# A change to a kernel

A Trainium2 kernel in raw Bass for eight cores. Each change is traced through the code before it is run; then its result is given, and at the end why.

## The inputs

From the reference program:

~~~python
D_MODEL = 1024
BATCH = 4
SEQ = 4096
DEPTH = 4
DEC_BATCH = 8
DEC_SEQ = 32
PAST_LEN = 1024
CHUNK = 64
N_MIXERS = 2
N_SGU_LAYERS = (DEPTH + 1) // 2
N_CONV_LAYERS = DEPTH // 2
SGU_CHUNK = 128
SGU_HEADS = 4
D_SGU_FFN = 6 * D_MODEL
D_SGU = D_SGU_FFN // 2
SGU_HEAD_DIM = D_SGU // SGU_HEADS
CONV_WIDTH = 31
CONV_STATE = CONV_WIDTH - 1
D_FF = -(-8 * D_MODEL // (3 * 256)) * 256
RMS_EPS = 1e-6
LN_EPS = 1e-5
kernel_name = "streaming_gmlp_conformer_conv_hybrid"
def setup_inputs(seed: int = 0) -> dict:
    key = jax.random.key(seed)
    ks = jax.random.split(key, 32)
    f32 = jnp.float32
    def nrm(k, shape, scale):
        return jax.random.normal(k, shape, f32) * scale
    def gain(k, shape):
        return 1.0 + 0.02 * jax.random.normal(k, shape, f32)
    return {
        "x_prompt": nrm(ks[0], (BATCH, SEQ, D_MODEL), 1.0),
        "x_sample": nrm(ks[1], (DEC_BATCH, DEC_SEQ, D_MODEL), 1.0),
        "state_conv": nrm(ks[2], (N_CONV_LAYERS, DEC_BATCH, CONV_STATE, D_MODEL), 0.5),
        "norm_mix_g": gain(ks[3], (DEPTH, D_MODEL)),
        "norm_ffn_g": gain(ks[4], (DEPTH, D_MODEL)),
        "norm_final_g": gain(ks[5], (D_MODEL,)),
        "sgu_w_in": nrm(ks[6], (N_SGU_LAYERS, D_MODEL, D_SGU_FFN), D_MODEL ** -0.5),
        "sgu_b_in": nrm(ks[7], (N_SGU_LAYERS, D_SGU_FFN), 0.02),
        "sgu_ln_g": gain(ks[8], (N_SGU_LAYERS, D_SGU)),
        "sgu_ln_b": nrm(ks[9], (N_SGU_LAYERS, D_SGU), 0.02),
        "sgu_w_s": nrm(ks[10], (N_SGU_LAYERS, SGU_HEADS, SGU_CHUNK, SGU_CHUNK), 0.5 * SGU_CHUNK ** -0.5),
        "sgu_b_s": gain(ks[11], (N_SGU_LAYERS, SGU_HEADS, SGU_CHUNK)),
        "sgu_w_out": nrm(ks[12], (N_SGU_LAYERS, D_SGU, D_MODEL), D_SGU ** -0.5),
        "sgu_b_out": nrm(ks[13], (N_SGU_LAYERS, D_MODEL), 0.02),
        "conv_w_pw1": nrm(ks[14], (N_CONV_LAYERS, D_MODEL, 2 * D_MODEL), D_MODEL ** -0.5),
        "conv_b_pw1": nrm(ks[15], (N_CONV_LAYERS, 2 * D_MODEL), 0.02),
        "conv_w_dw": nrm(ks[16], (N_CONV_LAYERS, CONV_WIDTH, D_MODEL), CONV_WIDTH ** -0.5),
        "conv_b_dw": nrm(ks[17], (N_CONV_LAYERS, D_MODEL), 0.02),
        "conv_ln_g": gain(ks[18], (N_CONV_LAYERS, D_MODEL)),
        "conv_ln_b": nrm(ks[19], (N_CONV_LAYERS, D_MODEL), 0.02),
        "conv_w_pw2": nrm(ks[20], (N_CONV_LAYERS, D_MODEL, D_MODEL), D_MODEL ** -0.5),
        "conv_b_pw2": nrm(ks[21], (N_CONV_LAYERS, D_MODEL), 0.02),
        "ffn_w_gate": nrm(ks[22], (DEPTH, D_MODEL, D_FF), D_MODEL ** -0.5),
        "ffn_w_up": nrm(ks[23], (DEPTH, D_MODEL, D_FF), D_MODEL ** -0.5),
        "ffn_w_down": nrm(ks[24], (DEPTH, D_FF, D_MODEL), D_FF ** -0.5),
    }
~~~

## The kernel

This version passes the check below. Parts that the changes do not touch are left out, as marked.

~~~python
import numpy as np
from contextlib import ExitStack
import concourse.bass as bass
import concourse.mybir as mybir
from concourse.bass_utils import run_bass_kernel_spmd
F32 = mybir.dt.float32
BF16 = mybir.dt.bfloat16
AF = mybir.ActivationFunctionType
ALU = mybir.AluOpType
NCORES = 8
D = 1024
KC = 8
DEPTH = 4
DSGU = 3072
DFF = 2816
ST_COLS = [(0, 1152), (1152, 1088)]
T_ALL = 2240
MAIN1 = 1024
OWN = [(0, 2080), (2080, 4096)]
NT = [264, 288]
NO = [256, 280]
NTW = 9
# ... lines 23 to 27 left out
NUG = 8
# ... lines 29 to 35 left out
PP_COLS = _off
class Nothing:
    def then_inc(self, sem, n):
        return self
# ... lines 40 to 59 left out
    def wait_ge(self, sem, value):
        if self.raw is not None and self.seen.get(sem.name, 0) < value:
            self.seen[sem.name] = value
            self.raw.wait_ge(sem, value)
# ... lines 64 to 69 left out
    def tick(self, key):
        self.n += self.step
        self.value[key] = self.n
        return self.sem, self.step
    def at(self, key):
        return self.sem, self.value.get(key, 0)
    def last(self):
        return self.sem, self.n
def build_program():
    nc = bass.Bass("TRN2", target_bir_lowering=False)
    def din(name, shape):
        return nc.dram_tensor(name, list(shape), F32, kind="ExternalInput").ap()
    def dout(name, shape):
        return nc.dram_tensor(name, list(shape), F32, kind="ExternalOutput").ap()
    xT = din("xT", [128, KC, T_ALL])
    flag_d = din("flag", [128, 1])
    pastT = din("pastT", [128, 2, KC * 4, 8])
    pp_d = din("pp", [128, PP_COLS])
    mask_d = din("mask", [128, 128])
    same_d = din("same", [128, 128])
# ... lines 90 to 102 left out
    yT = dout("yT", [128, KC, 2112])
    convT = dout("convT", [128, 2, 2, KC, 30])
    vout = dout("vout", [2, 32, DSGU])
    d_in = nc.dram_tensor("glu_by_phase", [KC, 128, 4, max(NT)], BF16, kind="Internal").ap()
    d_out = nc.dram_tensor("conv_by_phase", [KC, 4, 128, max(NO)], F32, kind="Internal").ap()
    with ExitStack() as es:
        def sb(name, shape, dt):
            return es.enter_context(nc.sbuf_tensor(name, list(shape), dt))
        xA = sb("xA", [128, KC, 1152], F32)
        hA = sb("hA", [128, KC, 1152], BF16)
        BIG = sb("BIG", [128, 30720], BF16)
        AUX = sb("AUX", [128, 15872], BF16)
        RING = sb("RING", [128, NSLOT, SLOT], BF16)
        SQ = sb("SQ", [128, 2, KC, 384], BF16)
        FT = sb("FT", [128, 6, 384], F32)
        WSF = sb("WSF", [128, 4, 128], F32)
        WSM = sb("WSM", [128, 4, 128], BF16)
# ... lines 120 to 123 left out
        ONES = sb("ONES", [128, 128], BF16)
        PPS = sb("PPS", [128, PP_COLS], F32)
# ... lines 126 to 132 left out
        ps = es.enter_context(nc.psum_tensor("ps", [128, 8, 512], F32))
        VS = SQ[:].rearrange("p a k n -> p (a k n)")[:, 0:2 * DSGU].bitcast(F32)
        VN = BIG[:, 0:10 * DSGU].rearrange("p (c n) -> p c n", n=DSGU)
        A_ = BIG[:, 0:22 * 1152].rearrange("p (c n) -> p c n", n=1152)
        GST = [BIG[:, 0:KC * 4 * n].rearrange("p (c r n) -> p c r n", c=KC, r=4) for n in NT]
# ... lines 138 to 140 left out
        CC = [BIG[:, 9216:9216 + 2 * KC * 4 * n].bitcast(F32).rearrange("p (c n) -> p c n", c=KC) for n in NO]
        SQE = BIG[:, 27136:27136 + 3 * 1120].rearrange("p (c n) -> p c n", n=1120)
        SQL = SQ[:].rearrange("p a k n -> p (a k n)")[:, 0:5 * 1120].rearrange("p (c n) -> p c n", n=1120)
        YS = [AUX[:, 0:6144].bitcast(F32).rearrange("p (c n) -> p c n", n=384),
              AUX[:, 6144:12288].bitcast(F32).rearrange("p (c n) -> p c n", n=384),
              BIG[:, 0:6144].bitcast(F32).rearrange("p (c n) -> p c n", n=384)]
        UG = AUX[:, 0:NUG * 1152].rearrange("p (c n) -> p c n", n=1152)
        BV = AUX[:, 9216:9216 + 2 * DSGU].bitcast(F32)
        CB = BV.rearrange("p (c n) -> p c n", n=128)
        VT = AUX[:, 0:3 * 1024].bitcast(F32).rearrange("p (c n) -> p c n", n=512)
        GB = FT[:, 0:3, :].rearrange("p a n -> p (a n)")[:, 0:1024].rearrange("p (c n) -> p c n", n=512)
        RSB = WSF[:].rearrange("p h i -> p (h i)")
        CO = AUX[:, 0:4480].bitcast(F32).rearrange("p (b g n) -> p b g n", b=2, g=4)
        TW = AUX[:, 4480:4480 + NTW * 1152].rearrange("p (b d m) -> p b d m", b=NTW, d=9)
# ... lines 155 to 162 left out
        def count(name, step=1):
            return Count(nc, es, name, step)
        c_mm = count("mm_done")
        c_sq = count("squares")
        c_ln = count("log_ms")
        c_rstd = count("rstd")
        c_vg = count("v_gelu")
        c_ug = count("u_gelu")
        c_rs = count("rowsum_copied")
# ... lines 172 to 175 left out
        c_lna = count("ln_scalars_act")
        c_hc = count("conv_h")
        c_cst = count("constants")
        c_wsm = count("ws_masked")
        c_vb = count("v_biased")
        c_h = count("h")
# ... lines 182 to 191 left out
        c_gated = count("u_gated")
        c_padz = count("pad_zeroed")
        c_flag = count("glu_flagged")
        c_cs = count("conv_bf16")
# ... lines 196 to 210 stand in the diff
        d_bs = count("d_bs", 16)
        d_bv = [count("d_bv%d" % i, 16) for i in range(6)]
        d_gb = [count("d_gb0", 16), count("d_gb1", 16)]
        d_v = count("d_vout", 16)
# ... lines 215 to 221 stand in the diff
        load_no = {}
        load_parts = {}
        last_group = {}
        def bank(key):
            return group_no[key] % 8
        def tiles_of(st):
            T = ST_COLS[st][1]
# ... lines 229 to 263 left out
            SGU_ORDER.append(("wo", _hd))
        def wo_order(hd):
# ... lines 266 to 271 stand in the diff
            kind, layer = site
            if kind == "m":
                return ("f", layer)
            return ("m", layer + 1) if layer + 1 < DEPTH else ("z", DEPTH)
        def conv_cols(st, tt):
            first = ([0, 64, 160], [0, 96, 192])[st]
            return first[tt], (first + [NO[st]])[tt + 1] - first[tt]
# ... lines 279 to 284 left out
        LN_MEAN, LN_RSTD = (0, 1, 4), (2, 3, 5)
        def wait_x(e, st, site, m, tt):
            kind, layer = site
            if kind == "f":
                e.wait_ge(*c_x.at(("mix", st, layer, m, tt)))
# ... lines 290 to 296 stand in the diff
            if g - 8 in freed_by:
                e.wait_ge(*freed_by[g - 8])
            return g % 8
        def free_bank(key, where):
            freed_by[group_no[key]] = where
        def wait_weights(e, key, group):
            last_group[key] = group
            if key not in load_no:
                return None
            s = load_no[key] % NSLOT
            e.wait_ge(*d_ring[s].at(key))
            return s
        def pe_stats(e, st, site, tiles, tt):
            c0, n = tiles[tt]
            key = ("norm", st, site, tt)
            b = wait_bank(e, key)
            for kc in range(KC):
                e.wait_ge(*c_sq.at((st, site, tt, kc)))
                mm = e.matmul(ps[:, b, 0:n], lhsT=ONES[:, :], rhs=SQ[:, tt % 2, kc, 0:n],
                              start=(kc == 0), stop=(kc == KC - 1))
            mm.then_inc(*c_mm.tick(key))
        def ring_view(s, off, kc, n):
            return RING[:, s or 0, off:off + kc * n].rearrange("p (k n) -> p k n", n=n)
        def pe_sgu(e, st, layer, t_v, tiles):
# ... lines 321 to 341 stand in the diff
                elif what == "mix":
                    pe_mix(e, st, l, idx, tiles, chunks)
                else:
                    for m, tt in wo_order(idx):
                        if idx == 3 and tt > 0 and m == 3:
                            pe_stats(e, st, ("f", layer), tiles, tt - 1)
                        pe_wo(e, st, l, idx, tiles, m, tt)
        def pe_rowsum(e, st, l):
            key = ("rs", st, l)
            b = wait_bank(e, key)
            for hd in range(4):
                e.wait_ge(*c_wsm.at((st, l, hd)))
                mm = e.matmul(ps[:, b, hd * 128:(hd + 1) * 128], lhsT=ONES[:, :], rhs=WSM[:, hd, :],
                              start=True, stop=True)
            mm.then_inc(*c_mm.tick(key))
        def pe_u(e, st, l, dc, tiles):
            for tt, (c0, n) in enumerate(tiles):
# ... lines 359 to 363 left out
                for kc in range(KC):
                    mm = e.matmul(ps[:, b, 0:n], lhsT=w[:, kc, off:off + 128], rhs=hA[:, kc, c0:c0 + n],
                                  start=(kc == 0), stop=(kc == KC - 1))
                mm.then_inc(*c_mm.tick(key))
        def pe_mix(e, st, l, dc, tiles, chunks):
            hd = dc // 6
            for tt, (c0, n) in enumerate(tiles):
                key = ("mix", st, l, dc, tt)
                b = wait_bank(e, key)
                for off, ci, rows, i0, w in mix_parts(st, c0, n):
                    e.wait_ge(*c_vn.at((st, l, ci)))
                    mm = e.matmul(ps[:, b, off:off + w], lhsT=VN[0:rows, ci, dc * 128:(dc + 1) * 128],
                                  rhs=WSM[0:rows, hd, i0:i0 + w], start=True, stop=True)
                mm.then_inc(*c_mm.tick(key))
        def pe_wo(e, st, l, hd, tiles, m, tt):
# ... lines 379 to 384 left out
            for kc in range(6):
                dc = hd * 6 + kc
                e.wait_ge(*c_gated.at((st, l, dc, tt)))
                mm = e.matmul(ps[:, b, 0:n], lhsT=w[:, kc, off:off + 128], rhs=UG[:, dc % NUG, c0:c0 + n],
# ... lines 389 to 437 left out
        def pe_pw2(e, st, l, m, tt, kc, b, c0, n):
# ... lines 439 to 443 left out
            mm = e.matmul(ps[:, b, 0:n], lhsT=w[:, kc, off:off + 128], rhs=hA[:, kc, c0:c0 + n],
# ... lines 445 to 447 left out
        def pe_ln(e, st, l, tt, q, kc, b):
            t0, k = conv_cols(st, tt)
# ... lines 450 to 455 left out
            mm = e.matmul(ps[:, b, 0:4 * k].rearrange("p (q n) -> p q n", q=4), lhsT=ONES[:, :],
# ... lines 457 to 460 left out
        def pe_ffn(e, st, layer, tiles):
            site = ("f", layer)
            for mb in range(11):
                for tt, (c0, n) in enumerate(tiles):
                    for j in range(2):
                        if mb == 0 and tt == 0 and j == 1:
                            pe_stats(e, st, site, tiles, 2)
                        for half in range(2):
# ... lines 469 to 472 left out
                            for kc in range(KC):
                                e.wait_ge(*c_h.at((st, site, tt, kc)))
                                mm = e.matmul(ps[:, b, 0:n], lhsT=w[:, kc, j * 128:(j + 1) * 128],
                                              rhs=hA[:, kc, c0:c0 + n], start=(kc == 0), stop=(kc == KC - 1))
                            mm.then_inc(*c_mm.tick(key))
            for m, tt in DOWN_ORDER:
# ... lines 479 to 485 left out
                for kc in range(22):
                    e.wait_ge(*c_glu.at(("a", st, layer, kc, tt)))
                    mm = e.matmul(ps[:, b, 0:n], lhsT=w[:, kc, :], rhs=A_[:, kc, c0:c0 + n],
                                  start=(kc == 0), stop=(kc == 21))
                mm.then_inc(*c_mm.tick(key))
        def prog_pe(e):
# ... lines 492 to 499 stand in the diff
                        pe_sgu(e, st, layer, t_a, t_b)
                    else:
                        pe_conv(e, st, layer, t_a, t_b)
                    pe_ffn(e, st, layer, t_f)
                pe_stats(e, st, ("z", DEPTH), t_final, 2)
        def act_square(e, st, site, tiles, tt, kc):
            c0, n = tiles[tt]
            if tt == 2:
                e.wait_ge(*c_mm.at(("norm", st, site, 0)))
            wait_x(e, st, site, kc, tt)
            e.activation(out=SQ[:, tt % 2, kc, 0:n], in_=xA[:, kc, c0:c0 + n],
                         func=AF.Square).then_inc(*c_sq.tick((st, site, tt, kc)))
        def act_rstd(e, st, site, tiles, tt):
            c0, n = tiles[tt]
            key = ("norm", st, site, tt)
            e.wait_ge(*c_mm.at(key))
            if tt == 2:
                e.wait_ge(*c_rstd.at((st, site, 0)))
                e.wait_ge(*c_h.at((st, site, 0, KC - 1)))
            e.activation(out=FT[:, tt % 2, 0:n], in_=ps[:, bank(key), 0:n], func=AF.Ln, scale=1.0 / D,
                         bias=EPS[:, 0:1]).then_inc(*c_ln.tick((st, site, tt)))
            free_bank(key, c_ln.at((st, site, tt)))
            e.wait_ge(*c_ln.at((st, site, tt)))
            e.activation(out=FT[:, 2 + tt % 2, 0:n], in_=FT[:, tt % 2, 0:n], func=AF.Exp,
                         scale=-0.5).then_inc(*c_rstd.tick((st, site, tt)))
        def act_norm_by_tile(e, st, site, tiles, first=0, end=3):
            for tt in range(first, end):
                for kc in range(KC):
                    if tt > 0 and kc == 3:
                        act_rstd(e, st, site, tiles, tt - 1)
                    act_square(e, st, site, tiles, tt, kc)
            if end == 3:
                act_rstd(e, st, site, tiles, 2)
        def act_sgu(e, st, layer, t_v, tiles):
            l = layer // 2
            chunks = chunks_of(t_v, st)
# ... lines 536 to 557 stand in the diff
                             bias=EPS[0:rows, 1:2]).then_inc(*c_vln.tick((st, l, g)))
                e.wait_ge(*c_vln.at((st, l, g)))
                e.activation(out=SC[0:rows, 2, g0:g1], in_=SC[0:rows, 0, g0:g1], func=AF.Exp,
                             scale=-0.5).then_inc(*c_vrs.tick((st, l, g)))
            for dc in range(24):
                for tt, (c0, n) in enumerate(tiles):
                    key = ("u", st, l, dc, tt)
                    e.wait_ge(*c_mm.at(key))
                    if dc < NUG:
                        e.wait_ge(*c_vg.at(("v", st, l, 5, chunks[-1][0])))
                    else:
                        e.wait_ge(*c_mm.at(("wo", st, l, (dc - NUG) // 6, KC - 1, tt)))
                    e.activation(out=UG[:, dc % NUG, c0:c0 + n], in_=ps[:, bank(key), 0:n], func=AF.Gelu_apprx_tanh,
                                 bias=pcol("binu", l * 24 + dc)).then_inc(*c_ug.tick(key))
                    free_bank(key, c_ug.at(key))
            if st == 1:
                e.wait_ge(*d_v.at(l))
            act_norm_by_tile(e, st, ("f", layer), tiles)
        def act_conv(e, st, layer, tiles_c1, tiles):
            l = layer // 2
# ... lines 578 to 583 stand in the diff
                             func=AF.Copy).then_inc(*c_past.tick(("sample", st, l)))
            for m2 in range(4):
                for tt, (c0, n) in enumerate(tiles_c1):
                    for j in range(2):
                        m = m2 * 2 + j
                        key = ("pw1", st, l, m, tt, 1)
                        e.wait_ge(*c_mm.at(key))
# ... lines 591 to 593 left out
                        free_bank(key, c_gate.at(key))
            for gi in range(32):
                key = ("conv", st, l, gi)
                e.wait_ge(*c_mm.at(key))
                if gi >= 8:
                    e.wait_ge(*d_cw[gi // 4 % 2].at((st, l, gi // 4 - 2)))
# ... lines 600 to 617 stand in the diff
            act_norm_by_tile(e, st, ("f", layer), tiles, 1, 3)
        def wait_conv_out(e, st, l, kc):
            e.wait_ge(*d_co[kc % 2].at((st, l, kc)))
        def act_conv_square(e, st, l, kc):
            wait_conv_out(e, st, l, kc)
            e.activation(out=squares_of(kc)[:, 0:4 * NO[st]], in_=CC[st][:, kc, :],
                         func=AF.Square).then_inc(*c_sq.tick((st, ("ln", l), kc)))
        def act_ln_mean(e, st, l, tt):
            t0, k = conv_cols(st, tt)
            n = 4 * k
            key = ("ln", st, l, tt, 0)
            mean, rstd = FT[:, LN_MEAN[tt], 0:n], FT[:, LN_RSTD[tt], 0:n]
# ... lines 630 to 635 left out
        def act_ln_rstd(e, st, l, tt):
            t0, k = conv_cols(st, tt)
            rstd = FT[:, LN_RSTD[tt], 0:4 * k]
            e.wait_ge(*c_lnd.at((st, l, tt, "var")))
            e.activation(out=rstd, in_=rstd, func=AF.Ln, bias=EPS[:, 1:2]).then_inc(
                *c_lna.tick((st, l, tt, "log")))
            e.wait_ge(*c_lna.at((st, l, tt, "log")))
            e.activation(out=rstd, in_=rstd, func=AF.Exp, scale=-0.5).then_inc(
                *c_lna.tick((st, l, tt, "rstd")))
        def act_silu(e, st, l, tiles, tt):
            c0, n = tiles[tt]
            for kc in range(KC):
                e.wait_ge(*c_lnm.at((st, l, tt, kc)))
                for col, w, t0 in out_parts(st, tt, c0, n):
                    h = e.activation(out=hA[:, kc, col:col + w].rearrange("p (t q) -> p q t", q=4),
                                     in_=CC[st][:, kc, :].rearrange("p (q n) -> p q n", q=4)[:, :, t0:t0 + w // 4],
                                     func=AF.Silu, scale=pcol("clng", l * 8 + kc), bias=pcol("clnb", l * 8 + kc))
                h.then_inc(*c_hc.tick((st, l, kc, tt)))
        def act_ffn(e, st, layer, tiles):
# ... lines 655 to 670 left out
            act_rstd(e, st, site, tiles, 0)
            for kc in range(KC - 2):
                act_square(e, st, site, tiles, 2, kc)
            act_square(e, st, site, tiles, 1, 7)
            act_rstd(e, st, site, tiles, 1)
            act_square(e, st, site, tiles, 2, 6)
# ... lines 677 to 694 stand in the diff
                        act_sgu(e, st, layer, t_a, t_b)
                    else:
# ... lines 697 to 699 left out
        def dve_h(e, st, site, tiles, tt, kcs):
            kind, layer = site
            c0, n = tiles[tt]
            e.wait_ge(*c_rstd.at((st, site, tt)))
            if kind == "z" and st == 1:
                e.wait_ge(*d_cst[0].at(1))
                e.wait_ge(*d_cst[1].at(1))
            for kc in kcs:
                wait_x(e, st, site, kc, tt)
                e.scalar_tensor_tensor(
                    out=YS[tt][:, kc, 0:n] if kind == "z" else hA[:, kc, c0:c0 + n], in0=xA[:, kc, c0:c0 + n],
                    scalar=pcol(GAIN[kind], (layer % DEPTH) * KC + kc), in1=FT[:, 2 + tt % 2, 0:n],
                    op0=ALU.mult, op1=ALU.mult).then_inc(*c_h.tick((st, site, tt, kc)))
        def dve_sgu_first(e, st, l):
            e.wait_ge(*d_ws.at((st, l)))
            e.wait_ge(*d_const[1].at("mask"))
            if (st, l) != (0, 0):
                e.wait_ge(*c_mm.at(("mix", st if l else 0, 1 - l, 23, 2)))
            for hd in range(4):
                e.tensor_tensor(out=WSM[:, hd, :], in0=WSF[:, hd, :], in1=MASK[:],
                                op=ALU.mult).then_inc(*c_wsm.tick((st, l, hd)))
# ... lines 721 to 732 stand in the diff
                e.wait_ge(*d_bv[nb].at((st, l)))
                if g >= 3:
                    nb0, _, ci0 = groups[g - 3][0:3]
                    e.wait_ge(*c_vg.at(("v", st, l, nb0, ci0)))
                e.tensor_tensor(out=VT[0:rows, g % 3, :], in0=ps[0:rows, bank(key), :],
                                in1=BV[0:rows, nb * 512:(nb + 1) * 512], op=ALU.add).then_inc(*c_vb.tick(key))
# ... lines 739 to 744 stand in the diff
                e.wait_ge(*c_vrs.at((st, l, g)))
                e.scalar_tensor_tensor(out=SC[0:rows, 3, g0:g1], in0=MV[0:rows, g0:g1, 0], scalar=-1.0,
                                       in1=SC[0:rows, 2, g0:g1], op0=ALU.mult, op1=ALU.mult).then_inc(
                                           *c_vsc.tick((st, l, g, "shift")))
            for (ci, cc0, rows, tt) in chunks:
                e.wait_ge(*c_vsc.at((st, l, 0 if rows == 128 else 1, "shift")))
                e.tensor_scalar(out=VN[0:rows, ci, :], in0=VN[0:rows, ci, :] if ci < 9 else VS[0:32, :],
                                scalar1=SC[0:rows, 2, ci:ci + 1], scalar2=SC[0:rows, 3, ci:ci + 1],
                                op0=ALU.mult, op1=ALU.add).then_inc(*c_vn.tick((st, l, ci)))
# ... lines 754 to 795 left out
        def dve_v_stats(e, st, l, group):
            nb, i, ci, cc0, rows, tt = group
# ... lines 798 to 840 left out
        def dve_conv(e, st, layer, tiles_c1, tiles):
# ... lines 842 to 846 left out
            for m2 in range(4):
                for tt, (c0, n) in enumerate(tiles_c1):
                    for j in range(2):
# ... lines 850 to 856 left out
                        t0 = (c0 - 96) // 4 if st == 0 else 8 + c0 // 4
# ... lines 858 to 861 left out
                        if n > nm:
# ... lines 863 to 876 left out
                            last = e.scalar_tensor_tensor(
                                out=CST[:, m, 30:62], in0=ps[:, b, nm:nm + 32], scalar=pcol("bpw1", l * 16 + m),
                                in1=FT[:, f, nm:nm + 32], op0=ALU.add, op1=ALU.mult)
                        last.then_inc(*c_glu.tick(c_glu.n + 1))
                        c_glu.value[("pd", st, l, m, tt)] = c_glu.n
                        if n > nm:
                            c_glu.value[("pds", st, l, m)] = c_glu.n
# ... lines 884 to 889 stand in the diff
                        if st == 0 and tt == 2:
                            e.wait_ge(*c_glu.at(("pd", st, l, m, tt)))
                            e.tensor_copy(out=TAIL[:, l, 4 * m:4 * m + 4, :],
                                          in_=GST[st][:, m, :, 256:264]).then_inc(*c_tail.tick((st, l, m)))
                        if c_glu.n - glu0 <= NTW:
                            dve_conv_weights(e, st, l, c_glu.n - glu0 - 1)
            for gi in range(32):
                if gi + NTW < 32:
                    dve_conv_weights(e, st, l, gi + NTW)
                if gi % 4 == 3 and gi >= 11:
                    dve_conv_copy(e, st, l, gi // 4 - 2)
            dve_conv_copy(e, st, l, KC - 2)
            dve_conv_copy(e, st, l, KC - 1)
# ... lines 903 to 917 stand in the diff
                dve_h(e, st, ("f", layer), tiles, tt - 1, range(KC))
            dve_h(e, st, ("f", layer), tiles, 2, range(KC))
        def dve_conv_weights(e, st, l, gi):
            e.wait_ge(*d_wt.at((st, l)))
            if gi >= NTW:
                e.wait_ge(*c_mm.at(("conv", st, l, gi - NTW)))
# ... lines 924 to 941 left out
        def dve_ln_var(e, st, l, tt):
            t0, k = conv_cols(st, tt)
# ... lines 944 to 951 left out
        def dve_ln_sub(e, st, l, tt, kcs):
            t0, k = conv_cols(st, tt)
            mean = FT[:, LN_MEAN[tt], 0:4 * k].rearrange("p (q n) -> p q n", q=4)
            for kc in kcs:
                c = CC[st][:, kc, :].rearrange("p (q n) -> p q n", q=4)[:, :, t0:t0 + k]
                e.wait_ge(*c_sq.at((st, ("ln", l), kc)))
                e.wait_ge(*c_cs.at((st, l, kc)))
                e.wait_ge(*c_lna.at((st, l, tt, "mean")))
                e.tensor_tensor(out=c, in0=c, in1=mean, op=ALU.subtract).then_inc(*c_lns.tick((st, l, tt, kc)))
        def dve_ln_mul(e, st, l, tt, kcs):
            t0, k = conv_cols(st, tt)
# ... lines 963 to 972 stand in the diff
            for mb in range(11):
                for tt, (c0, n) in enumerate(tiles):
                    for j in range(2):
                        mc = mb * 2 + j
                        key = ("gu", st, layer, mc, tt, 1)
                        e.wait_ge(*c_mm.at(key))
# ... lines 979 to 1003 left out
            if layer == DEPTH - 1:
                e.wait_ge(*c_mm.at(("dn", st, layer, KC - 1, 2)))
            dve_h(e, st, site, tiles, 2, range(KC))
        def prog_dve(e):
            e.memset(ONES[:], 1.0)
            e.memset(EPS[:, 0:1], RMS_EPS)
            e.memset(EPS[:, 1:2], LN_EPS).then_inc(*c_cst.tick("ones"))
# ... lines 1011 to 1022 stand in the diff
                        dve_sgu(e, st, layer, t_a, t_b)
# ... lines 1024 to 1026 left out
        def ring_load(e, key, parts):
# ... lines 1028 to 1030 left out
            if r >= NSLOT:
                before = [k for k, i in load_no.items() if i == r - NSLOT][0]
                e.wait_ge(*c_mm.at(last_group.get(before)))
            off = 0
            for src in parts:
                k, n = src.shape
# ... lines 1037 to 1051 stand in the diff
                    l = layer // 2
                    if layer % 2 == 0:
                        for nb in range(6):
                            ring_load(e, ("wv", st, l, nb), [w_in[l, :, DSGU + nb * 512:DSGU + (nb + 1) * 512]])
# ... lines 1056 to 1062 left out
                    else:
                        if st + l > 0:
                            e.wait_ge(*c_tw.at((st if l else 0, 1 - l, 31)))
                        e.dma_start(out=WT[:], in_=wt_d[l]).then_inc(*d_wt.tick((st, l)))
                        for m2 in range(4):
                            ring_load(e, ("wp1", st, l, m2), [w_pw1[l, :, m2 * 256:(m2 + 1) * 256],
                                                              w_pw1[l, :, D + m2 * 256:D + (m2 + 1) * 256]])
# ... lines 1070 to 1077 stand in the diff
                        ring_load(e, ("wd", st, layer, m), [w_down[layer, :, m * 128:(m + 1) * 128]])
        def sp_sgu(e, st, l):
            layer = 2 * l
            first = (st, l) == (0, 0)
            ps_, pl_ = (st, 0) if l else (0, 1)
            if first:
                e.wait_ge(*c_cst.at("same"))
# ... lines 1085 to 1101 left out
            if st == 1:
# ... lines 1103 to 1112 left out
                e.dma_start(out=vout[l], in_=VS[0:32, :]).then_inc(*d_v.tick(l))
        def sp_bias(e, st, l, nb):
# ... lines 1115 to 1136 stand in the diff
            e.wait_ge(*d_cw[kc % 2].at((st, l, kc)))
            if kc >= 2:
                e.wait_ge(*d_co[kc % 2].at((st, l, kc - 2)))
            e.dma_start(out=CC[st][:, kc, :].rearrange("p (q n) -> p q n", q=4),
                        in_=d_out[kc, :, :, 0:NO[st]].rearrange("g (c q) n -> (g c) q n", q=4)).then_inc(
                            *d_co[kc % 2].tick((st, l, kc)))
        def sp_glu(e, st, l, kc):
            for tt in range(3):
                e.wait_ge(*c_glu.at(("pd", st, l, kc, tt)))
            e.wait_ge(*c_flag.at((st, l, kc, 0)))
            e.wait_ge(*c_padz.at((st, l)))
            e.wait_ge(*c_past.at(("prompt", st, l)))
# ... lines 1149 to 1159 stand in the diff
            e.dma_start(out=XT[st][:, kc, :, :],
# ... lines 1161 to 1191 stand in the diff
        for prog in programs:
            prog(Engine(None, ""))
# ... lines 1194 to 1220 left out
def kernel(x_prompt, x_sample, state_conv, norm_mix_g, norm_ffn_g, norm_final_g,
# ... lines 1222 to 1226 left out
    pp = np.zeros((128, PP_COLS), np.float32)
# ... lines 1228 to 1246 left out
    same = np.repeat(np.repeat(np.eye(32, dtype=np.float32), 4, axis=1), 4, axis=0)
# ... lines 1248 to 1276 left out
        xT = np.ascontiguousarray(cols.reshape(T_ALL, 8, 128).transpose(2, 1, 0))
# ... lines 1278 to 1308 left out
~~~

## The check

Each version is built for the chip and then run in the instruction-level simulator with its race detector on. The run must end, and the outputs must be finite and agree with the reference within bounds. A version can fail by a data race, a semaphore race, a deadlock, NaN or inf, wrong values, a read of memory that it has not written, or a refusal by the build. The simulator fills memory that was never written with NaN and refuses most reads of bytes that still belong to an earlier tile. The race detector takes semaphore waits and drains, with what follows from them, as order. Queue order serves between TensorE's matmuls and transposes, except in the row-tile case below; on another engine it does not order a compute instruction's write after an earlier compute instruction's read, whatever the distance. It also counts as data races, when nothing orders them, two engines on one PSUM bank and 32-partition quadrant, reads included; two matmuls from different row tiles of one tiling mode into one bank and quadrant; and two Pool instructions in which different Q7 cores both read or both write the same 16 partitions, the cores being counted from each operand's start partition. A wait on an engine's compute instruction covers its earlier compute instructions. Most reads of SBUF or PSUM bytes last written under another tensor's name are refused, padding included.

## Change 1, to the kernel above

~~~diff
--- before.py
+++ after.py
@@ -196,15 +196,14 @@
         c_tw = count("conv_weights")
         c_lnd = count("ln_scalars_dve")
         c_lns = count("ln_sub")
-        c_lnp = count("ln_sub_pool")
         c_lnm = count("ln_mul")
         d_const = [count("d_const%d" % i, 16) for i in range(5)]
-        d_x = {(tt, kc): count("d_x%d_%d" % (tt, kc), 16) for tt in range(3) for kc in range(KC)}
-        d_y = {(tt, kc): count("d_y%d_%d" % (tt, kc), 16) for tt in range(3) for kc in range(KC)}
+        d_x = {(tt, a): count("d_x%d_%d" % (tt, a), 16) for tt in range(3) for a in range(2)}
+        d_y = {(tt, a): count("d_y%d_%d" % (tt, a), 16) for tt in range(3) for a in range(2)}
         d_ring = [count("d_ring%d" % i, 16) for i in range(NSLOT)]
         d_wt = count("d_wt", 16)
         d_xi = [count("d_xi%d" % i, 16) for i in range(2)]
-        d_gi = count("d_glu_out", 16)
+        d_gi = [count("d_glu_out%d" % i, 16) for i in range(2)]
         d_cw = [count("d_conv_out%d" % i, 16) for i in range(2)]
         d_co = [count("d_co%d" % i, 16) for i in range(2)]
         d_ws = count("d_ws", 16)
@@ -215,7 +214,7 @@
         d_cst = [count("d_cst0", 16), count("d_cst1", 16)]
         every = [c_mm, c_sq, c_ln, c_rstd, c_vg, c_ug, c_rs, c_gate, c_past, c_tail, c_cc, c_lna,
                  c_hc, c_cst, c_wsm, c_vb, c_vln, c_vrs, c_h, c_glu, c_x, c_vst, c_vsc, c_vn, c_vs, c_cb, c_mixf,
-                 c_gated, c_padz, c_flag, c_cs, c_tw, c_lnd, c_lns, c_lnp, c_lnm, d_ws, d_bs, d_v, d_wt, d_gi] + d_cw + d_bv + d_xi + d_co \
+                 c_gated, c_padz, c_flag, c_cs, c_tw, c_lnd, c_lns, c_lnm, d_ws, d_bs, d_v, d_wt] + d_gi + d_cw + d_bv + d_xi + d_co \
             + d_const + d_ring + d_gb + d_cst + list(d_x.values()) + list(d_y.values())
         group_no = {}
         freed_by = {}
@@ -266,6 +265,13 @@
             if hd < 3:
                 return [(m, tt) for m in range(KC) for tt in range(3)]
             return [(m, tt) for tt in range(3) for m in range(KC)]
+        def v_order(l, chunks):
+            out = []
+            first = 2 if l == 0 else 0
+            for tt in range(3 if first else 0):
+                here = [c for c in chunks if c[3] == tt]
+                out += [(nb, nb * len(here) + i) + c for nb in range(first) for i, c in enumerate(here)]
+            return out + [(nb, i) + c for nb in range(first, 6) for i, c in enumerate(chunks)]
         def v_groups(st, chunks):
             return [(0, 0, 8, 128), (1, 8, 10, 32)] if st == 1 else [(0, chunks[0][0], 9, 128)]
         def next_site(site):
@@ -290,7 +296,7 @@
             elif layer > 0:
                 e.wait_ge(*c_x.at(("ffn", st, layer - 1, m, tt)))
             else:
-                e.wait_ge(*d_x[tt, m].at(st))
+                e.wait_ge(*d_x[tt, m // 4].at(st))
         def wait_bank(e, key):
             g = len(group_no)
             group_no[key] = g
@@ -321,21 +327,24 @@
             l = layer // 2
             site = ("m", layer)
             chunks = chunks_of(t_v, st)
-            for nb in range(6):
-                for i, (ci, cc0, rows, tt) in enumerate(chunks):
-                    if nb == 0 and i == 2:
-                        pe_stats(e, st, site, t_v, 2)
-                    key = ("v", st, l, nb, ci)
-                    b = wait_bank(e, key)
-                    s = wait_weights(e, ("wv", st, l, nb), key)
-                    wv = ring_view(s, 0, 8, 512)
-                    for kc in range(KC):
-                        e.wait_ge(*c_h.at((st, site, tt, kc)))
-                        mm = e.matmul(ps[0:rows, b, :], lhsT=hA[:, kc, cc0:cc0 + rows], rhs=wv[:, kc, :],
-                                      start=(kc == 0), stop=(kc == KC - 1))
-                    mm.then_inc(*c_mm.tick(key))
-                    if nb == 1 and i == 0:
-                        pe_rowsum(e, st, l)
+            if l == 0:
+                pe_stats(e, st, site, t_v, 0)
+            for nb, i, ci, cc0, rows, tt in v_order(l, chunks):
+                if l == 1 and nb == 0 and i == 2:
+                    pe_stats(e, st, site, t_v, 2)
+                key = ("v", st, l, nb, ci)
+                b = wait_bank(e, key)
+                s = wait_weights(e, ("wv", st, l, nb), key)
+                wv = ring_view(s, 0, 8, 512)
+                for kc in range(KC):
+                    e.wait_ge(*c_h.at((st, site, tt, kc)))
+                    mm = e.matmul(ps[0:rows, b, :], lhsT=hA[:, kc, cc0:cc0 + rows], rhs=wv[:, kc, :],
+                                  start=(kc == 0), stop=(kc == KC - 1))
+                mm.then_inc(*c_mm.tick(key))
+                if l == 0 and nb < 2 and tt < 2 and i == 3:
+                    pe_stats(e, st, site, t_v, tt + 1)
+                if nb == 2 and i == 0:
+                    pe_rowsum(e, st, l)
             for what, idx in SGU_ORDER:
                 if what == "u":
                     pe_u(e, st, l, idx, tiles)
@@ -492,8 +501,6 @@
             e.wait_ge(*c_cst.at("ones"))
             for st in range(NST):
                 plan, t_final = tiles_of(st)
-                pe_stats(e, st, ("m", 0), plan[0][0], 0)
-                pe_stats(e, st, ("m", 0), plan[0][0], 1)
                 for layer in range(DEPTH):
                     t_a, t_b, t_f = plan[layer]
                     if layer % 2 == 0:
@@ -536,22 +543,30 @@
             if (st, l) == (1, 0):
                 for c in d_y.values():
                     e.wait_ge(*c.at(0))
-            for nb in range(6):
-                for i, (ci, cc0, rows, tt) in enumerate(chunks):
-                    key = ("v", st, l, nb, ci)
-                    if ci < 9:
-                        dst = VN[0:rows, ci, nb * 512:(nb + 1) * 512]
-                    else:
-                        dst = VS[0:32, nb * 512:(nb + 1) * 512]
-                    e.wait_ge(*c_vb.at(key))
-                    e.activation(out=dst, in_=VT[0:rows, (nb * len(chunks) + i) % 3, :],
-                                 func=AF.Gelu_apprx_tanh).then_inc(*c_vg.tick(key))
-                    if nb == 1 and i == 0:
-                        rs = ("rs", st, l)
-                        e.wait_ge(*c_mm.at(rs))
-                        e.wait_ge(*c_wsm.at((st, l, 3)))
-                        e.activation(out=RSB, in_=ps[:, bank(rs), :], func=AF.Copy).then_inc(*c_rs.tick(rs))
-                        free_bank(rs, c_rs.at(rs))
+            site = ("m", layer)
+            e.wait_ge(*d_const[0].at("pp"))
+            for g, (nb, i, ci, cc0, rows, tt) in enumerate(v_order(l, chunks)):
+                key = ("v", st, l, nb, ci)
+                if ci < 9:
+                    dst = VN[0:rows, ci, nb * 512:(nb + 1) * 512]
+                else:
+                    dst = VS[0:32, nb * 512:(nb + 1) * 512]
+                if l == 0 and nb < 2 and (tt, i) in ((0, 0), (1, 0)):
+                    for kc in range(KC):
+                        act_square(e, st, site, t_v, tt + 1, kc)
+                e.wait_ge(*c_vb.at(key))
+                if ci == 9:
+                    e.wait_ge(*c_mm.at(("norm", st, site, 2)))
+                e.activation(out=dst, in_=VT[0:rows, g % 3, :],
+                             func=AF.Gelu_apprx_tanh).then_inc(*c_vg.tick(key))
+                if l == 0 and nb < 2 and tt < 2 and i == 3:
+                    act_rstd(e, st, site, t_v, tt + 1)
+                if nb == 2 and i == 0:
+                    rs = ("rs", st, l)
+                    e.wait_ge(*c_mm.at(rs))
+                    e.wait_ge(*c_wsm.at((st, l, 3)))
+                    e.activation(out=RSB, in_=ps[:, bank(rs), :], func=AF.Copy).then_inc(*c_rs.tick(rs))
+                    free_bank(rs, c_rs.at(rs))
             for g, g0, g1, rows in v_groups(st, chunks):
                 e.wait_ge(*c_vsc.at((st, l, g1 - 1, "mv")))
                 e.activation(out=SC[0:rows, 0, g0:g1], in_=MV[0:rows, g0:g1, 1], func=AF.Ln,
@@ -578,6 +593,7 @@
             e.wait_ge(*c_mm.at(("dn", st, layer - 1, KC - 1, 2)))
             if st == 1:
                 e.wait_ge(*c_tail.at((0, l, KC - 1)))
+                e.wait_ge(*d_const[4].at("pastf"))
                 e.activation(out=GSTA[st][:, :, 0:8], in_=TAIL[:, l, :, :],
                              func=AF.Copy).then_inc(*c_past.tick(("prompt", st, l)))
                 e.activation(out=GSTA[st][:, :, 272:280], in_=PASTF[:, l, :, :],
@@ -600,18 +616,19 @@
                 e.activation(out=CO[:, gi // 4 % 2, gi % 4, 0:NO[st]], in_=ps[:, bank(key), 0:NO[st]], func=AF.Identity,
                              bias=pcol("bdwq", l * 32 + gi)).then_inc(*c_cc.tick((st, l, gi)))
                 free_bank(key, c_cc.at((st, l, gi)))
-                if gi % 4 == 3 and gi >= 11:
-                    act_conv_square(e, st, l, gi // 4 - 2)
+                if gi % 4 == 3 and gi >= 15:
+                    act_conv_square(e, st, l, gi // 4 - 3)
+            act_conv_square(e, st, l, KC - 3)
             act_conv_square(e, st, l, KC - 2)
             e.activation(out=SC[:, 1, 0:1], in_=EPS[:, 1:2], func=AF.Ln)
             act_conv_square(e, st, l, KC - 1)
             act_ln_mean(e, st, l, 0)
+            act_ln_rstd(e, st, l, 0)
             act_ln_mean(e, st, l, 1)
-            act_ln_rstd(e, st, l, 0)
+            act_ln_rstd(e, st, l, 1)
             act_ln_mean(e, st, l, 2)
-            act_ln_rstd(e, st, l, 1)
+            act_silu(e, st, l, tiles, 0)
             act_ln_rstd(e, st, l, 2)
-            act_silu(e, st, l, tiles, 0)
             act_silu(e, st, l, tiles, 1)
             act_norm_by_tile(e, st, ("f", layer), tiles, 0, 1)
             act_silu(e, st, l, tiles, 2)
@@ -677,18 +694,13 @@
             act_square(e, st, site, tiles, 2, 7)
             act_rstd(e, st, site, tiles, 2)
         def prog_act(e):
-            e.wait_ge(*c_cst.at("same"))
-            e.wait_ge(*d_const[0].at("pp"))
-            e.wait_ge(*d_const[4].at("pastf"))
+            e.wait_ge(*c_cst.at("ones"))
             for st in range(NST):
                 plan, t_final = tiles_of(st)
                 site, tiles = ("m", 0), plan[0][0]
-                for tt in range(3):
-                    for kc in range(KC):
-                        act_square(e, st, site, tiles, tt, kc)
-                    if tt > 0:
-                        act_rstd(e, st, site, tiles, tt - 1)
-                act_rstd(e, st, site, tiles, 2)
+                for kc in range(KC):
+                    act_square(e, st, site, tiles, 0, kc)
+                act_rstd(e, st, site, tiles, 0)
                 for layer in range(DEPTH):
                     t_a, t_b, t_f = plan[layer]
                     if layer % 2 == 0:
@@ -721,12 +733,14 @@
         def dve_sgu(e, st, layer, t_v, tiles):
             l = layer // 2
             chunks = chunks_of(t_v, st)
-            groups = [(nb, i) + c for nb in range(6) for i, c in enumerate(chunks)]
+            groups = v_order(l, chunks)
             if (st, l) == (1, 0):
                 for c in d_y.values():
                     e.wait_ge(*c.at(0))
             for g, (nb, i, ci, cc0, rows, tt) in enumerate(groups):
                 key = ("v", st, l, nb, ci)
+                if l == 0 and (nb, i) == (2, 0):
+                    dve_sgu_first(e, st, 0)
                 if i == 0 and nb in (3, 4):
                     dve_cb(e, st, l, nb - 3)
                 e.wait_ge(*c_mm.at(key))
@@ -739,6 +753,8 @@
                 free_bank(key, c_vb.at(key))
                 if g >= 2:
                     dve_v_stats(e, st, l, groups[g - 2])
+                if l == 0 and nb < 2 and tt < 2 and i == 3:
+                    dve_h(e, st, ("m", 0), t_v, tt + 1, range(KC))
             for group in groups[-2:]:
                 dve_v_stats(e, st, l, group)
             for g, g0, g1, rows in v_groups(st, chunks):
@@ -884,6 +900,7 @@
                         free_bank(key, c_glu.at(("pd", st, l, m, tt)))
                         if (st, l, tt) == (0, 0, 0):
                             e.wait_ge(*c_glu.at(("pd", st, l, m, tt)))
+                            e.wait_ge(*d_const[3].at("flag"))
                             e.tensor_scalar(out=GST[st][:, m, :, 0:8], in0=GST[st][:, m, :, 0:8],
                                             scalar1=FLAG[:, 0:1], scalar2=None, op0=ALU.mult).then_inc(
                                                 *c_flag.tick((st, l, m, tt)))
@@ -903,15 +920,19 @@
             dve_ln_var(e, st, l, 0)
             dve_ln_sub(e, st, l, 0, range(3))
             dve_ln_var(e, st, l, 1)
-            dve_ln_sub(e, st, l, 0, range(3, KC))
+            for m in range(KC):
+                dve_ln_mul(e, st, l, 0, (m,))
+                if m + 3 < KC:
+                    dve_ln_sub(e, st, l, 0, (m + 3,))
             dve_ln_var(e, st, l, 2)
-            dve_ln_mul(e, st, l, 0, range(KC))
             for m in range(KC):
                 dve_ln_sub(e, st, l, 1, (m,))
                 dve_ln_mul(e, st, l, 1, (m,))
             for m in range(KC):
                 dve_pw2(e, st, layer, tiles, m, 0)
-            dve_ln_mul(e, st, l, 2, range(KC))
+            for m in range(KC):
+                dve_ln_sub(e, st, l, 2, (m,))
+                dve_ln_mul(e, st, l, 2, (m,))
             for tt in (1, 2):
                 for m in range(KC):
                     dve_pw2(e, st, layer, tiles, m, tt)
@@ -963,10 +984,7 @@
             rstd = FT[:, LN_RSTD[tt], 0:4 * k].rearrange("p (q n) -> p q n", q=4)
             for kc in kcs:
                 c = CC[st][:, kc, :].rearrange("p (q n) -> p q n", q=4)[:, :, t0:t0 + k]
-                if tt < 2:
-                    e.wait_ge(*c_lns.at((st, l, tt, kc)))
-                else:
-                    e.wait_ge(*c_lnp.at((st, l, kc)))
+                e.wait_ge(*c_lns.at((st, l, tt, kc)))
                 e.wait_ge(*c_lna.at((st, l, tt, "rstd")))
                 e.tensor_tensor(out=c, in0=c, in1=rstd, op=ALU.mult).then_inc(*c_lnm.tick((st, l, tt, kc)))
         def dve_ffn(e, st, layer, tiles):
@@ -1011,12 +1029,9 @@
             e.wait_ge(*d_const[2].at("same"))
             e.tensor_copy(out=SAME[:], in_=WSF[:, 0, :]).then_inc(*c_cst.tick("same"))
             e.wait_ge(*d_const[0].at("pp"))
-            e.wait_ge(*d_const[3].at("flag"))
             for st in range(NST):
                 plan, t_final = tiles_of(st)
-                dve_sgu_first(e, st, 0)
-                for tt in range(3):
-                    dve_h(e, st, ("m", 0), plan[0][0], tt, range(KC))
+                dve_h(e, st, ("m", 0), plan[0][0], 0, range(KC))
                 for layer in range(DEPTH):
                     t_a, t_b, t_f = plan[layer]
                     if layer % 2 == 0:
@@ -1037,15 +1052,6 @@
                 e.dma_start(out=ring_view(s, off, k // 128, n),
                             in_=src.rearrange("(k p) n -> p k n", p=128)).then_inc(*d_ring[s].tick(key))
                 off += k // 128 * n
-        def pool_ln_sub(e, st, l):
-            t0, k = conv_cols(st, 2)
-            mean = FT[:, LN_MEAN[2], 0:4 * k].rearrange("p (q n) -> p q n", q=4)
-            for kc in range(KC):
-                c = CC[st][:, kc, :].rearrange("p (q n) -> p q n", q=4)[:, :, t0:t0 + k]
-                e.wait_ge(*c_sq.at((st, ("ln", l), kc)))
-                e.wait_ge(*c_cs.at((st, l, kc)))
-                e.wait_ge(*c_lna.at((st, l, 2, "mean")))
-                e.tensor_tensor(out=c, in0=c, in1=mean, op=ALU.subtract).then_inc(*c_lnp.tick((st, l, kc)))
         def prog_pool(e):
             for st in range(NST):
                 for layer in range(DEPTH):
@@ -1070,8 +1076,8 @@
                         for s in range(2):
                             ring_load(e, ("wp2", st, l, s), [w_pw2[l, :, s * 512:(s + 1) * 512]])
                     for mb in range(11):
-                        if layer % 2 == 1 and mb == 1:
-                            pool_ln_sub(e, st, l)
+                        if layer % 2 == 1 and mb == 0:
+                            e.wait_ge(*c_sq.at((st, ("ln", l), KC - 1)))
                         ring_load(e, ("wgu", st, layer, mb), [w_gate[layer, :, mb * 256:(mb + 1) * 256],
                                                               w_up[layer, :, mb * 256:(mb + 1) * 256]])
                     for m in range(KC):
@@ -1115,22 +1121,34 @@
             e.dma_start(out=BV[:, nb * 512:(nb + 1) * 512],
                         in_=binv_d[l, nb * 512:(nb + 1) * 512].partition_broadcast(128)).then_inc(
                             *d_bv[nb].tick((st, l)))
+        def sp_x(e, st, tt):
+            g0, T = ST_COLS[st]
+            c0, n = [(0, 384), (384, 384), (768, T - 768)][tt]
+            for a in range(2):
+                if st == 1:
+                    e.wait_ge(*c_h.at((0, ("z", DEPTH), tt, 4 * a + 3)))
+                    e.wait_ge(*c_sq.at((0, ("z", DEPTH), tt, 4 * a + 3)))
+                e.dma_start(out=xA[:, 4 * a:4 * a + 4, c0:c0 + n],
+                            in_=xT[:, 4 * a:4 * a + 4, g0 + c0:g0 + c0 + n]).then_inc(*d_x[tt, a].tick(st))
         def sp_conv_out(e, st, l):
-            for kc in range(4):
+            for kc in range(5):
                 sp_glu(e, st, l, kc)
-                sp_conv_in(e, st, l, kc)
+                if kc > 0:
+                    sp_conv_in(e, st, l, kc - 1)
             if st == 1:
                 e.wait_ge(*c_glu.at(("pd", st, l, KC - 1, 2)))
                 e.dma_start(out=convT[:, l, 0, :, :], in_=CST[:, :, 0:30]).then_inc(*d_cst[0].tick(l))
                 e.dma_start(out=convT[:, l, 1, :, :], in_=CST[:, :, 32:62]).then_inc(*d_cst[1].tick(l))
-            for kc in range(4, KC):
+            for kc in range(5, KC):
                 sp_glu(e, st, l, kc)
-                sp_conv_in(e, st, l, kc)
+                sp_conv_in(e, st, l, kc - 1)
             for kc in range(KC):
                 e.wait_ge(*c_cc.at((st, l, 4 * kc + 3)))
                 e.dma_start(out=d_out[kc, :, :, 0:NO[st]].rearrange("g p n -> p g n"),
                             in_=CO[:, kc % 2, :, 0:NO[st]]).then_inc(*d_cw[kc % 2].tick((st, l, kc)))
-                if kc > 0:
+                if kc == 0:
+                    sp_conv_in(e, st, l, KC - 1)
+                else:
                     sp_conv_back(e, st, l, kc - 1)
             sp_conv_back(e, st, l, KC - 1)
         def sp_conv_back(e, st, l, kc):
@@ -1149,11 +1167,12 @@
             e.wait_ge(*c_past.at(("sample", st, l)))
             if st == 1:
                 e.wait_ge(*c_glu.at(("pds", st, l, kc)))
-            if kc > 0:
-                e.wait_ge(*d_gi.at((st, l, kc - 1)))
-            e.dma_start(out=d_in[kc, :, :, 0:NT[st]], in_=GST[st][:, kc, :, :]).then_inc(*d_gi.tick((st, l, kc)))
+            if kc > 1:
+                e.wait_ge(*d_gi[kc % 2].at((st, l, kc - 2)))
+            e.dma_start(out=d_in[kc, :, :, 0:NT[st]],
+                        in_=GST[st][:, kc, :, :]).then_inc(*d_gi[kc % 2].tick((st, l, kc)))
         def sp_conv_in(e, st, l, kc):
-            e.wait_ge(*d_gi.at((st, l, kc)))
+            e.wait_ge(*d_gi[kc % 2].at((st, l, kc)))
             e.wait_ge(*c_tail.at((st, l, kc)))
             if kc >= 2:
                 e.wait_ge(*d_xi[kc % 2].at((st, l, kc - 2)))
@@ -1161,31 +1180,28 @@
                         in_=d_in[kc, :, :, 0:NT[st]].rearrange("(g c) r n -> (c r) g n", g=4)).then_inc(
                             *d_xi[kc % 2].tick((st, l, kc)))
         def prog_sp(e):
-            e.dma_start(out=PPS[:], in_=pp_d).then_inc(*d_const[0].tick("pp"))
+            for tt in range(3):
+                sp_x(e, 0, tt)
+                if tt == 0:
+                    e.dma_start(out=PPS[:], in_=pp_d).then_inc(*d_const[0].tick("pp"))
+                    e.dma_start(out=WSF[:, 0, 0:128], in_=same_d).then_inc(*d_const[2].tick("same"))
+                    sp_bias(e, 0, 0, 0)
             e.dma_start(out=MASK[:], in_=mask_d).then_inc(*d_const[1].tick("mask"))
-            e.dma_start(out=WSF[:, 0, :], in_=same_d).then_inc(*d_const[2].tick("same"))
             e.dma_start(out=FLAG[:], in_=flag_d).then_inc(*d_const[3].tick("flag"))
             e.dma_start(out=PASTF[:], in_=pastT).then_inc(*d_const[4].tick("pastf"))
             for st in range(NST):
-                g0, T = ST_COLS[st]
-                for tt, (c0, n) in enumerate([(0, 384), (384, 384), (768, T - 768)]):
-                    for kc in range(KC):
-                        if st == 1:
-                            e.wait_ge(*c_h.at((0, ("z", DEPTH), tt, kc)))
-                            e.wait_ge(*c_sq.at((0, ("z", DEPTH), tt, kc)))
-                        e.dma_start(out=xA[:, kc, c0:c0 + n], in_=xT[:, kc, g0 + c0:g0 + c0 + n]).then_inc(
-                            *d_x[tt, kc].tick(st))
-                    if (st, tt) == (0, 0):
-                        sp_bias(e, 0, 0, 0)
                 for l in range(2):
                     sp_sgu(e, st, l)
                     sp_conv_out(e, st, l)
                 _, t_final = tiles_of(st)
                 for tt, (c0, n) in enumerate(t_final):
                     o = c0 - 128 if st == 0 else MAIN1 + c0
-                    for kc in range(KC):
-                        e.wait_ge(*c_h.at((st, ("z", DEPTH), tt, kc)))
-                        e.dma_start(out=yT[:, kc, o:o + n], in_=YS[tt][:, kc, 0:n]).then_inc(*d_y[tt, kc].tick(st))
+                    for a in range(2):
+                        e.wait_ge(*c_h.at((st, ("z", DEPTH), tt, 4 * a + 3)))
+                        e.dma_start(out=yT[:, 4 * a:4 * a + 4, o:o + n],
+                                    in_=YS[tt][:, 4 * a:4 * a + 4, 0:n]).then_inc(*d_y[tt, a].tick(st))
+                    if st == 0:
+                        sp_x(e, 1, tt)
             for c in list(d_y.values()) + d_cst + [d_v]:
                 e.wait_ge(*c.last())
         programs = (prog_pe, prog_act, prog_dve, prog_pool, prog_sp)
~~~

### Trace

1. The diff, in order.
   - Counters: `c_lnp` goes. `d_x` and `d_y` become keyed (tt, half). `d_gi` becomes two semaphores.
   - `v_order` is new: for l=0 it runs nb 0 and 1 tile by tile. `wait_x` uses `d_x[tt, m // 4]`.
   - `pe_sgu`, `prog_pe`: the m0 stats move inside V for l=0. Rowsum moves to nb 2.
   - `act_sgu`, `prog_act`: squares and rstd of m0 tiles 1 and 2 move into V (SQ, FT). Tile 0 stays in front. The "pp" wait moves, and `ci == 9` gets a norm wait.
   - `act_conv`: "pastf" wait, squares one kc later, new LN order.
   - DVE: `v_order`, later `dve_sgu_first`, `dve_h` inside V, later flag wait, LN subtraction of tile 2 on DVE.
   - Pool: `pool_ln_sub` becomes one `c_sq` wait at mb 0.
   - SP: `sp_x` loads half tiles, with stripe 1's loads placed between stripe 0's outputs. Conv input runs one kc behind.

2. `v_order`, st=0, l=0: three chunks per 384-column tile. The i values are 0,1,2 (nb 0) and 3,4,5 (nb 1), so `i == 3` occurs once per tile, for `tt < 2` at g=3 and g=9. Can the engines lock? ACT at g=0 squares tile 1. PE after g=3 runs stats 1. ACT after gelu 3 runs rstd 1, which needs `c_vb` of g=3, and DVE issues that before its `dve_h` of tile 1. g=6 to 9 repeats this for tile 2. No cycle. The VT slot is `g % 3` on both engines, and the reuse wait reads `groups[g - 3]`.

3. VS aliases both halves of SQ. In st=1, chunk 9 writes VS. Squares of tile 2 go into SQ[0] at the tile-1 entry with i=0, before chunk 9, and PE reads them in norm 2. `if ci == 9: e.wait_ge(*c_mm.at(("norm", st, site, 2)))` closes it. That PE norm also follows norms 0 and 1.

4. `dve_sgu_first` for l=0 now precedes the vb of (2,0). PE first needs WSM in rowsum after v(2,0), and ACT copies RSB over WSF after `c_wsm` of head 3. SAME is copied out of WSF before SP's `c_cst.at("same")` lets the next load in. Ordered. GB overlaps FT[0..2]; the lines that load it are left out.

5. Removed ACT waits: EPS is set before the "ones" tick. `pcol` is first used after the new "pp" wait, and PASTF after "pastf". FLAG is waited for at its printed multiply. These reads stay defined.

6. LN on FT slots (0,1,4) and (2,3,5). ACT does mean0, rstd0, mean1, rstd1, mean2, silu0, rstd2. DVE does var0, sub0[0..2], var1, mul0 with the remaining sub0, var2, sub1/mul1, pw2 tile 0, sub2/mul2. rstd0 needs var0, mean2 follows rstd1, which needs var1, and DVE's var2 comes before it enters pw2. No cycle among the printed waits. `c_lns` orders each multiply after its subtraction. pe_conv's body is left out.

7. Conv squares: gi=15,19,23,27,31 give kc 0 to 4, then 5, 6, 7: all eight once. At gi=15 ACT needs d_co of kc 0, which SP issues after `c_cc` of gi=7. SP order is glu0, glu1, in0, ..., glu7, in6, and in7 after the first d_out. d_gi[0] carries even kc and d_gi[1] odd, with a wait on kc-2 before reuse, so a full count names one transfer. conv 3 needs input 0, not 7, as far as the printed lines tell; the PE wait is left out. Pool's added wait needs only the conv phase, whose weights are queued ahead of it.

8. xA reload: could `sp_x(e, 1, 0)` overwrite columns still in use? conv_cols starts 0, 64, 160 times 4, plus 128, suggest final tiles 128..384, 384..768, 768..1152; tiles_of is left out. The load of 0..384 waits for `c_h` and `c_sq` of z tile 0 at kc 3 and 7. xA itself looks covered.

9. What else did the old position of those loads order? Before, SP issued every stripe-0 `yT` store first, each behind `c_h.at((st, ("z", DEPTH), tt, kc))` for tt up to 2. Hence any stripe-1 `d_x` arrival implied that all of DVE's final `dve_h` was finished. Now `sp_x(e, 1, 0)` is issued after tt=0's stores alone.

10. Follow the FT users at the stripe boundary. ACT ends stripe 0 with `act_rstd` of z tile 2, whose Exp writes FT[2]. DVE then runs `dve_h(e, st, site, tiles, 2, range(KC))`, eight instructions reading `FT[:, 2 + tt % 2, 0:n]`, i.e. FT[2], and ticking `c_h` (0, z, 2, kc).
   ACT goes on to stripe 1: squares of tile 0 wait for `d_x[0, m // 4].at(1)`, then `act_rstd(e, 1, ("m", 0), tiles, 0)` waits for its norm matmul and writes FT[0] by Ln and FT[2] by Exp. Only `if tt == 2:` waits on `c_h`; for tt=0 there is none.

11. Is ACT's Exp ordered after those DVE reads by another path?
   - Through d_x[0, *]: the DMA waits for z tile 0 only (`c_h` and `c_sq`, kc 3 and 7), which DVE ticks before tile 2.
   - Through PE: it issues z stats 2, then with l=0 goes straight to `pe_stats(e, st, site, t_v, 0)`. This needs `c_sq` of stripe 1 and a bank. The group eight back lies among the last down projections and z norms. A down group can be released by DVE's residual or an ACT copy, a norm by `c_ln`; neither is DVE's z tile-2 output.
   - Through ACT: the d_y waits sit in `act_sgu`, after this rstd. Having waited for the z norm 2 matmul orders nothing on DVE.
   - Its own `c_ln` wait concerns ACT alone.
   No path remains. ACT's write of FT[2] and DVE's reads of FT[2] for z tile 2 are a write after read on two engines. The Trainium skill's overview states that engines run independently and synchronise only through semaphores, so queue positions give nothing here.

12. Inside stripe 1, rstd of tile 2 also writes FT[2], but it waits for `c_h` of tile 0. Only the boundary is open. FT[3] is written in rstd of tile 1, at g=3, past the d_y waits at the top of `act_sgu`; d_y of (2, 1) implies z tile 2 complete, so that one is ordered.

13. Weighing: the V reorder, LN moves and conv pipelining close on printed waits or touch left-out lines with no contradiction. The early stripe-1 loads drop the transitive wait that protected FT[2]. The missing order exists on every schedule, so a detector that works from waits should report it, even if DMA latency would often let DVE finish first. The forecast is a data race on FT[2] at the change of stripe, between ACT's rstd of m0 tile 0 and DVE's final-norm multiply of tile 2.

Verdict before the run: it fails with a data race (chance of passing: 7 in 100).

### Result

The version failed with a data race.

~~~text
RaceCondition: Single-core race (core 0)
WRITE(FT) without proper synchronization with prior op READ(FT) which is DVE instruction #1683, but this WRITE is only synchronized with DVE instructions through #1671.
Prior Instruction I-37073 : DVE TensorScalarPtr out=[dt.float32@BIG_set+2688:[[15360, 128], [1, 384]]] in=[dt.float32@xA_set+8832:[[9216, 128], [1, 384]], dt.float32@PPS_set+71:[[376, 128], [1, 1]], dt.float32@FT_set+768:[[2304, 128], [1, 384]]] op0=AluOpType.mult reverse0=False op1=AluOpType.mult reverse1=False apply_transpose=False is_tensor_scalar_addr=False is_scalar_tensor_tensor=True is_tensor_tensor_scan=False negate_second_output=False  update:S[h]++1
Current Instruction I-30769 : ACT Activation out=[dt.float32@FT_set+768:[[2304, 128], [1, 384]]] in=[dt.float32@FT_set:[[2304, 128], [1, 384]], 0, -0.5, 0] func=ActivationFunctionType.Exp  update:S[rstd]++1
~~~

## Trying a fix

Steps 9 to 11 found it: `FT_set+768` is FT[2]; DVE #1683, with `xA_set+8832` and `BIG_set+2688`, is `dve_h` of z tile 2 at kc 7. ACT's Exp is ordered only through #1671. A wait on that last `c_h` in `prog_act` restores the order.

~~~diff
--- before.py
+++ after.py
@@ -701,4 +701,6 @@
                 for kc in range(KC):
                     act_square(e, st, site, tiles, 0, kc)
+                if st == 1:
+                    e.wait_ge(*c_h.at((0, ("z", DEPTH), 2, KC - 1)))
                 act_rstd(e, st, site, tiles, 0)
                 for layer in range(DEPTH):
~~~

The wait stands before both writes of `act_rstd` and covers all eight DVE reads of FT[2]. DVE's final multiplies need nothing from stripe 1, so no cycle appears. The half-tile loads and their early place stay. What remains is a fault in stripe 1 that the first report hid, in the `v_order` path with chunk 9 or in left-out SP loads into FT; stripe 0 ran most of the same lines, so a pass is likely. Chance of passing: 86 in 100.

The patched version passed the check.

The run confirms that waiting for the last `c_h` of z tile 2 closes the race, and that the checker finds no further fault in stripe 1; the patched version was not run on a chip. It is a cure: a real order before Ln and Exp. It gives up the overlap of this `act_rstd` with the final `dve_h`; stripe 1's early loads and its squares of tile 0 do not stand behind the new wait. `act_rstd` itself could carry the wait.

## Why change 1 failed

A write after a read on two engines needs a wait, or a chain of waits, from the reader to the writer. The Trainium skill's architecture page calls unsynchronised concurrent access to the same memory a real hazard. Before the change the chain ran through SP: every stripe 0 `yT` store, each after its `c_h`, was issued before any stripe 1 load, so a stripe 1 square followed the whole final `dve_h`. A chip could give wrong final outputs when DVE is late; not run.

The trace in hindsight. The forecast was right. Step 9 decided it, by asking what else the old place of the loads had ordered; steps 10 and 11 carried it to the exact slot and pair. One sentence of step 11 is too wide: having waited for the z norm 2 matmul does order something on DVE, because PE has by then waited in `pe_ffn` for `c_h` of the last layer, which DVE ticks in `dve_h`. It does not order the z tile 2 reads, so the conclusion stands. Step 8 inferred tile 2 as 768..1152 with `tiles_of` left out; the message's xA offset and count of 384 agree with that. Step 11's remark on the bank group eight back rested on left-out lines; the result bears out its conclusion. Steps 4, 6 and 7 leaned on left-out GB, `pe_conv` and conv PE lines; the pass of the patched version leaves the checker with no complaint there.

To carry over. When a change moves an instruction ahead of waits that it used to follow, as the next stripe's loads here, list every buffer, scratch slots included, that those waits protected indirectly, and find a wait or a chain of waits for each that still needs the order.
